# A change to a kernel

A Trainium2 kernel in raw Bass. Each change is traced through the code before it is run; then its result is given, and at the end why.

## The inputs

From the reference program:

~~~python
D_MODEL = 1024
BATCH = 1
SEQ = 256
DEPTH = 1
M_HEADS = 4
M_HEAD_DIM = D_MODEL // (2 * M_HEADS)
M_CHUNK = 64
CONV_W = 4
A_HEADS = 8
A_KV_GROUPS = 2
A_HPG = A_HEADS // A_KV_GROUPS
A_HEAD_DIM = D_MODEL // (2 * A_HEADS)
CMP_BLOCK = 32
CMP_STRIDE = 16
SEL_BLOCK = 64
SEL_TOP_N = 16
WINDOW = 512
Q_BLOCK = 128
FORCED_BONUS = 1e3
NUM_BUCKETS = 32
MAX_DISTANCE = 128
N_EXPERTS = 32
TOP_K = 4
D_EXPERT = D_MODEL
SWIGLU_LIMIT = 7.0
SWIGLU_ALPHA = 1.702
EXPERT_ROWS = 128
EPS = 1e-6
D_MIX = M_HEADS * M_HEAD_DIM + A_HEADS * A_HEAD_DIM
SPLIT_SIZES = (
    M_HEADS * M_HEAD_DIM,
    M_HEADS * M_HEAD_DIM,
    M_HEADS * M_HEAD_DIM,
    M_HEADS * M_HEAD_DIM,
    M_HEADS,
    M_HEADS,
    A_HEADS * A_HEAD_DIM,
    A_KV_GROUPS * A_HEAD_DIM,
    A_KV_GROUPS * A_HEAD_DIM,
    A_KV_GROUPS * A_HEAD_DIM,
    A_KV_GROUPS * A_HEAD_DIM,
    A_KV_GROUPS * A_HEAD_DIM,
    A_KV_GROUPS * A_HEAD_DIM,
    A_HEADS * 3,
)
D_IN = sum(SPLIT_SIZES)
IDX_DIM = 64
def setup_inputs(seed=0):
    out = dict(first_inputs(seed))
    for name, value in second_inputs(seed + 1).items():
        if name != "x":
            out[name + "_2"] = value
    return out
def setup_inputs(seed=0):
    import zlib
    import numpy as np
    out = dict(_drawn_inputs(seed))
    spreads = {}
    factors = {'g_post_ffn': 4.075,
     'pos_cmp_k': 200.0,
     'b_router': 4.311,
     'b_up': 8.0,
     'b_down': 8.0,
     'ada_b_2': 8.0,
     'q_norm_g_2': 8.0,
     'k_norm_g_2': 8.0,
     'idx_k_ln_g_2': 83.279,
     'idx_k_ln_b_2': 200.0,
     'conv_b_2': 8.0,
     'd_skip_2': 5.772,
     'ssm_norm_g_2': 3.676,
     'a_log_2': 29.384}
    for name, (base, spread) in spreads.items():
        noise = np.random.default_rng([zlib.crc32(name.encode()), seed]).standard_normal(out[name].shape)
        drawn = base * np.exp(spread * noise) if base else spread * noise
        out[name] = jnp.asarray(drawn.astype(out[name].dtype))
    for name, factor in factors.items():
        out[name] = (out[name] * factor).astype(out[name].dtype)
    return out
~~~

## The kernel

This version passes the check below. Parts that the changes do not touch are left out, as marked.

~~~python
import itertools
import math
from contextlib import ExitStack, nullcontext
import numpy as np
import concourse.bass as bass
from concourse import mybir
F32 = mybir.dt.float32
F32R = mybir.dt.float32r
BF16 = mybir.dt.bfloat16
I32 = mybir.dt.int32
ALU = mybir.AluOpType
ACT = mybir.ActivationFunctionType
AX = mybir.AxisListType
P = 128
SEQ = 256
TT = SEQ // P
D = 1024
KT = D // P
EPS = 1e-6
NEG = -1e30
MH, MD = 4, 128
AH, AD = 8, 64
CMP_BLOCK, CMP_STRIDE = 32, 16
NCMP = (SEQ - CMP_BLOCK) // CMP_STRIDE + 1
NBUCKET, MAXDIST = 32, 128
NE, TOPK = 32, 4
DE = D
LIMIT, ALPHA = 7.0, 1.702
QH, KVH, HD = 8, 2, 128
IH, ID = 4, 64
KEEP = min(256, SEQ // 4)
ROT, IROT = HD // 4, ID // 4
THETA = 500000.0
SH, SP, SG, SN = 32, 64, 4, 128
DI = SH * SP
XBC = DI + 2 * SG * SN
SLOTS = 5
RV = 3 * P - 1
def t5_bucket(dist):
    n = np.maximum(dist, 0)
    max_exact = NBUCKET // 2
    nf = np.maximum(n, 1).astype(np.float32)
    large = max_exact + (np.log(nf / np.float32(max_exact)) / np.float32(math.log(MAXDIST / max_exact))
                         * np.float32(NBUCKET - max_exact)).astype(np.int32)
    return np.where(n < max_exact, n, np.minimum(large, NBUCKET - 1))
C_ID, C_ONES, C_TRI, C_TRIS, C_ZERO, C_CM, C_CMT, C_IOTA = (i * P for i in range(8))
C_FREQ = 8 * P
C_VALC = C_FREQ + ROT // 2 + IROT // 2
C_SEL3 = C_VALC + TT * NCMP
C_LATER = C_SEL3 + NE
C_FLIP = C_LATER + P
C_PICK = C_FLIP + P
C_SUM4 = C_PICK + 1
C_W = C_SUM4 + 32
K_RV = 0
K_NEG = RV
K_W = 2 * RV
def shape_constants():
    c = np.zeros((P, C_W), np.float32)
    i, j = np.arange(P)[:, None], np.arange(P)[None, :]
    c[:, C_ID:C_ID + P] = i == j
    c[:, C_ONES:C_ONES + P] = 1
    c[:, C_TRI:C_TRI + P] = i <= j
    c[:, C_TRIS:C_TRIS + P] = i < j
    c[:, C_LATER:C_LATER + P] = i > j
    c[:, C_FLIP:C_FLIP + P] = i + j == P - 1
    c[:, C_CM:C_CM + P] = np.where(j <= i, 0, NEG)
    c[:, C_CMT:C_CMT + P] = np.where(i <= j, 0, NEG)
    c[:, C_IOTA:C_IOTA + P] = j
    for at, rot in ((C_FREQ, ROT), (C_FREQ + ROT // 2, IROT)):
        c[:, at:at + rot // 2] = np.power(np.float32(THETA), -(np.arange(0, rot, 2, dtype=np.float32) / np.float32(rot)))
    for t in range(TT):
        ok = CMP_STRIDE * np.arange(NCMP)[None, :] + CMP_BLOCK - 1 <= t * P + i
        c[:, C_VALC + t * NCMP:C_VALC + (t + 1) * NCMP] = ok
    c[:, C_PICK] = np.arange(P) % 32 == 0
    for r in range(P):
        c[r, C_SUM4 + 4 * (r // 16) + r % 4] = 1
    c[:, C_SEL3:C_SEL3 + NE] = np.arange(P)[:, None] % 32 == np.arange(NE)[None, :]
    k = np.zeros((NBUCKET, K_W), np.float32)
    dist = 2 * P - 1 - np.arange(RV)
    b = np.arange(NBUCKET)[:, None]
    k[:, K_RV:K_RV + RV] = (t5_bucket(dist)[None, :] == b) & (dist >= 0)[None, :]
    k[:, K_NEG:K_NEG + RV] = np.where(dist >= 0, 0, NEG)
    return c, k
R1 = {"c": (0, 8), "c_2": (8, 8), "g_pre_mix": (16, 8), "g_post_mix": (24, 8), "g_pre_ffn": (32, 8),
      "g_post_ffn": (40, 8), "norm_g_2": (48, 8), "ssm_norm_g_2": (56, 16), "conv_b_2": (72, 24)}
R2 = {"b_ada": (0, 48), "ada_b_2": (48, 24)}
N_POS = 2 * (CMP_BLOCK // 2)
R3 = {"conv_qk": (0, 32), "conv_w_2": (32, 96)}
COLS = {}
for base, rows in ((0, R1), (96, R2), (168 + N_POS, R3)):
    for name, (at, n) in rows.items():
        COLS[name] = (base + at, n)
# ... lines 94 to 100 stand in the diff
USE1 = [("mod", m) for m in range(4)]
USE1 += [("in", "qa"), ("in", "kv"), ("in", "tok"), ("mod", 4), ("mod", 5), ("in", "q"), ("mod", 6), ("mod", 7), ("in", "k"),
         ("mod", 8), ("in", "v"), ("mod", 9), ("mod", 10), ("mod", 11), ("in", "o")]
USE1 += [("out", 0), ("mod", 12), ("out", 1), ("mod", 13), ("mod", 14), ("mod", 15), ("mod", 16), ("mod", 17)]
N_OF = {use: n for n, use in enumerate(USE1)}
def slab_of(kind, which):
    if kind == "in":
        return ("w_in", 0, IN_PARTS[which])
    if kind == "out":
        return ("w_out", 0, [(0, 512 * which, 512)])
    return ("w_ada", 0, [(0, 512 * which, 512)]) if which < 12 else ("ada_w_2", 0, [(0, 512 * (which - 12), 512)])
SLABS1 = [slab_of(*use) for use in USE1]
P_Q, P_K, P_V, P_ZA, P_QI, P_KI, P_WI, P_ZS, P_XBC, P_DT, P_G = (
    0, 1024, 1280, 1536, 2560, 2816, 2880, 2884, 4932, 8004, 8036)
def halves(name, row, c0):
    return [(name, row, [(0, c0 + 256 * c, 256)]) for c in range(2)]
Z_G = [(P_ZS, P_G + D), (P_ZS + 512, P_G + D + 512), (P_ZS + 1024, P_G), (P_ZS + 1536, P_G + 512)]
UNITS2 = sum((halves("w_in_2", 0, c) for c in (P_Q, P_Q + 512, P_K)), [])
UNITS2 += [("w_in_2", 0, [(0, P_QI, 256)]), ("w_in_2", 0, [(0, P_QI + 256, 68), (68, P_DT, 32)])]
U_ZA = len(UNITS2)
UNITS2 += halves("w_in_2", 0, P_ZA)
U_XBC = len(UNITS2)
UNITS2 += sum((halves("w_in_2", 0, P_XBC + 512 * n) for n in range(6)), [])
UNITS2 += halves("w_in_2", 0, P_ZA + 512)
U_ZS = len(UNITS2)
UNITS2 += sum((halves("w_in_2", 0, c) for pair in Z_G for c in pair), [])
U_ATT = len(UNITS2)
UNITS2 += halves("w_branch_att_2", 0, 0) + halves("w_branch_att_2", 0, 512)
U_SSM = len(UNITS2)
UNITS2 += [("w_branch_ssm_2", 0, [(0, P * c, P)]) for c in range(KT)]
U_OUT = len(UNITS2)
UNITS2 += halves("w_out_2", 0, 0) + halves("w_out_2", 0, 512)
PLAIN = {0, 1, U_ZA - 1} | set(range(U_XBC, U_ZS - 2)) | {U_ATT, U_ATT + 1}
SPLIT = {u: s for s, u in enumerate(u for u in range(len(UNITS2)) if u not in PLAIN)}
SPLIT_UNIT = list(SPLIT)
RAWS, STAGES = 3, 3
BC = {"q_norm_g_2": (0, HD), "k_norm_g_2": (HD, HD), "idx_k_ln_g_2": (2 * HD, ID), "idx_k_ln_b_2": (2 * HD + ID, ID),
      "dt_bias_2": (2 * HD + 2 * ID, SH), "a_log_2": (2 * HD + 2 * ID + SH, SH), "d_skip_2": (2 * HD + 2 * ID + 2 * SH, SH)}
TWO_PI_HIGH = 6.28125
TWO_PI_LOW = 2 * math.pi - TWO_PI_HIGH
ROUNDER = 1.5 * 2 ** 23
class Steps:
    def __init__(self, order):
        self.order = order
        self.n = 0
        self.counts = {}
    def link(self, eng, ins):
        self.n += 1
        ins.then_inc(self.order, 1)
        eng.wait_ge(self.order, self.n)
    def done(self, eng, ins, sem):
        n = self.counts.get(sem.name, 0) + 1
        self.counts[sem.name] = n
        ins.then_inc(sem, 1)
        eng.wait_ge(sem, n)
def two_layers(nc, A, cst_in, c32_in, out):
    with ExitStack() as ctx:
        sems = {}
        def sb(name, shape, dt=F32, at=ctx):
            return at.enter_context(nc.sbuf_tensor(name, shape, dt))
        def sm(name):
            if name not in sems:
                sems[name] = nc.alloc_semaphore(name)
            return sems[name]
        def retire(names):
            nc.clear_and_free_semaphores([sems.pop(name) for name in names.split()])
            nc.all_engine_barrier()
        ps = ctx.enter_context(nc.psum_tensor("ps", [P, 8, 512], F32))
        cst = sb("cst", [P, C_W])
        cols = sb("cols", [P, NCOLS])
        ring_low = sb("ring_low", [P, 2, KT, 512])
        xT = sb("xT", [P, KT, SEQ])
        hT = sb("hT", [P, KT, SEQ])
        rstd = sb("rstd", [P, SEQ])
        mod = sb("mod", [P, 48])
        mod2 = sb("mod2", [P, 24])
        silc = sb("silc", [P, 2, KT])
        gain = sb("gain", [P, KT])
        wr = sb("wr", [P, KT, NE])
        br = sb("br", [1, NE])
        idn = cst[:, C_ID:C_ID + P]
        ones = cst[:, C_ONES:C_ONES + P]
        slots = [ring_low[:, i] for i in range(2)]
        def more_slots(name, n):
            stack = ctx.enter_context(ExitStack())
            ring_high = sb(name, [P, n - 2, KT, 512], at=stack)
            slots[2:] = [ring_high[:, i] for i in range(n - 2)]
# ... lines 188 to 201 left out
        def load_slab(sp, n, spec, stream=""):
            slot = n % len(slots)
            if n >= len(slots):
                sp.wait_ge(sm(f"{stream}slab_used"), n - len(slots) + 1)
            name, row, parts = spec
            for at, c0, w in parts:
                src = A[name][row:row + D, c0:c0 + w].rearrange("(k p) n -> p k n", p=P)
                sp.dma_start(slots[slot][:, :, at:at + w], src).then_inc(sm(f"{stream}slab_ready{slot}"), 16)
# ... lines 210 to 212 left out
        def load_unit(sp, u):
# ... lines 214 to 219 left out
            for at, c0, w in parts:
                tall = U_SSM <= u < U_OUT
                src = A[name][row:row + (DI if tall else D), c0:c0 + w].rearrange("(k p) n -> p k n", p=P)
# ... lines 223 to 230 left out
        def slab_count(specs, n):
            return 16 * sum(len(specs[m][2]) for m in range(n % len(slots), n + 1, len(slots)))
        def columns_by_tokens(pe, n, bank, src=None, first=True, last=True):
            src = hT if src is None else src
            for j in range(4):
                for k in range(KT):
                    mm = pe.matmul(ps[:, bank + j // 2, (j % 2) * SEQ:(j % 2 + 1) * SEQ],
                                   slots[n % len(slots)][:, k, j * P:(j + 1) * P], src[:, k, :],
                                   start=(first and k == 0), stop=(last and k == KT - 1), skip_group_check=not (first and last))
            return mm
        def half_slab(pe, n, j2, bank, src, come=None):
            for j in (2 * j2, 2 * j2 + 1):
                for k in range(KT):
                    if come and j == 0:
                        pe.wait_ge(sm(come), k + 1)
                    mm = pe.matmul(ps[:, bank, (j % 2) * SEQ:(j % 2 + 1) * SEQ], slots[n % len(slots)][:, k, j * P:(j + 1) * P],
                                   src[:, k, :], start=(k == 0), stop=(k == KT - 1))
            return mm
        def mod_row(pe, n, which, bank):
            for kk in range(2):
                for q in range(4):
                    k = 2 * q + kk
                    mm = pe.matmul(ps[32 * q:32 * q + 32, bank, :], silc[:, which, k:k + 1].to_broadcast([P, 32]),
                                   slots[n % len(slots)][:, k, :], start=(kk == 0), stop=(kk == 1))
# ... lines 255 to 270 left out
        def norm_squares(act, src, sq, tiles, after=None):
            for i, k in enumerate(tiles):
                if after:
                    act.wait_ge(sm(after[0]), after[1] + i + 1)
                S.done(act, act.activation(sq[:, k, :], src[:, k, :], ACT.Square), sm("sq_ready"))
        def norm_sums(pe, sq, bank, signal, ready, first, per=1):
            for k in range(KT):
                pe.wait_ge(sm(ready), first + k // per + 1)
                mm = pe.matmul(ps[:, bank, 0:SEQ], ones, sq[:, k, :], start=(k == 0), stop=(k == KT - 1))
            mm.then_inc(sm(signal), 1)
        def norm_rstd(dve, bank, after):
            dve.wait_ge(*after)
            V.done(dve, dve.tensor_scalar(rstd[:], ps[:, bank, 0:SEQ], 1.0 / D, EPS, ALU.mult, ALU.add), sm("mean_square"))
            dve.wait_ge(sm("rms_ready"), V.counts["mean_square"])
            V.link(dve, dve.reciprocal(rstd[:], rstd[:]))
        def norm_root(act, nth):
            act.wait_ge(sm("mean_square"), nth)
            S.done(act, act.activation(rstd[:], rstd[:], ACT.Sqrt), sm("rms_ready"))
        att = ctx.enter_context(ExitStack())
        TB = sb("TB", [P, AH, SEQ], at=att)
        room0 = sb("room0", [P, 2 * AH * SEQ], at=att)
        tbr = room0[:, AH * SEQ:].rearrange("p (s n) -> p s n", s=AH)
        relb = sb("relb", [NBUCKET, AH], at=att)
        qkT = sb("qkT", [P, 2 * MH, SEQ], at=att)
        mrow = sb("mrow", [P, 2, 512], at=att)
        mrows = sb("mrows", [P, P], at=att)
        vm = sb("vm", [P, TT, MH * MD], at=att)
        oT = sb("oT", [P, MH, SEQ], at=att)
        qaT = sb("qaT", [P, AH // 2, SEQ], at=att)
        tokz = sb("tokz", [P, TT, 288], at=att)
        kc4 = sb("kc4", [P, 4, SEQ], at=att)
        room1 = sb("room1", [P, 2 * AH * P], at=att)
        zc = sb("zc", [P, 4, SEQ + 3], at=att)
        wck = room0[:, 0:CMP_BLOCK // 2 * AD].rearrange("p (l e) -> p l e", l=CMP_BLOCK // 2)
        wcv = room1[:, 0:CMP_BLOCK // 2 * AD].rearrange("p (l e) -> p l e", l=CMP_BLOCK // 2)
        posT = cols[:, 168:168 + N_POS].rearrange("p (kind l) -> p kind l", kind=2)
        bgate = sb("bgate", [P, 8], at=att)
        gt = sb("gt", [P, TT, 8], at=att)
        lf = sb("lf", [P, TT, MH], at=att)
        nab = sb("nab", [P, TT, MH], at=att)
        F = sb("F", [P, TT, MH], at=att)
        aa = sb("aa", [P, TT, MH], at=att)
        nM = sb("nM", [P, TT, MH], at=att)
        em = sb("em", [P, TT, MH], at=att)
        den = sb("den", [P, TT, MH], at=att)
        L1 = sb("L1", [P, AH, SEQ], at=att)
        L0 = sb("L0", [P, AH, P], at=att)
        LM = sb("LM", [P, 4 * MH * P], at=att)
        LM1 = LM[:, 0:2 * MH * P].rearrange("p (h s) -> p h s", h=MH)
        LM0 = LM[:, 2 * MH * P:3 * MH * P].rearrange("p (h s) -> p h s", h=MH)
        WT1 = LM[:, 3 * MH * P:].rearrange("p (h s) -> p h s", h=MH)
        kin = sb("kin", [P, 2, CMP_BLOCK // 2, 2, NCMP], at=att)
        kvx = sb("kvx", [P, 2, SEQ], at=att)
        kcm = sb("kcm", [P, 2, NCMP], at=att)
        vcm = sb("vcm", [NCMP, 2, AD], at=att)
        ksw = sb("ksw", [P, 2, SEQ], at=att)
        Lc = sb("Lc", [P, TT, AH, NCMP], at=att)
        nmax = sb("nmax", [P, 5, TT, AH], at=att)
        esum = sb("esum", [P, 5, TT, AH], at=att)
        mix = hT
        WT0 = zc[:].rearrange("p j t -> p (j t)")[:, 0:MH * P * 2].rearrange("p (h t) -> p h t", h=MH)
        PT0 = room0[:].rearrange("p (b s t) -> p b s t", b=2, s=AH)
        PT1 = room1[:].rearrange("p (b s t) -> p b s t", b=2, s=AH)
        PcT = qkT[0:NCMP]
        xtok = L1[:].rearrange("p s n -> p (s n)").rearrange("p (t d) -> p t d", t=TT)
        first_rows = LM[:]
        sq = qkT[:]
        rows123 = kin[:].rearrange("p a l g i -> p (a l g i)")
        rows1, rows2, rows3 = rows123[0:96, 0:P], rows123[0:72 + N_POS, P:2 * P], rows123[:, 2 * P:3 * P]
        c32 = zc[:].rearrange("p j t -> p (j t)")[0:NBUCKET, 0:K_W]
        rv = kvx[:].rearrange("p k t -> p (k t)")[0:AH, 0:RV]
        UNITS = [(b, t) for b in range(2) for t in (1, 0)]
        HALVES1 = [(name, h) for name in INS for h in range(2)]
        ROUNDS = [[(b, t, s, q) for s in range(t + 1) for q in range(2)] for b, t in UNITS]
        TURN_BANK = [(3, 4, 3, 4), (5, 6), (3, 4, 5, 6), (3, 4), (3, 4, 3, 4)]
        ROUND_AT = [0, 4, 6, 10, 12, 16]
        def gate_of(c, t):
            return tokz[:, t, 264:288].rearrange("p (hh par c) -> p c par hh", hh=4, par=2)[:, c]
        with nc.Block() as block:
            @block.sync
            def _(sp):
                sp.dma_start(xtok, A["x"].rearrange("(t p) d -> p t d", p=P)).then_inc(sm("x_in"), 16)
                for n in range(N_OF["in", "o"] + 1 + SLOTS):
                    load_slab(sp, n, SLABS1[n])
            @block.gpsimd
            def _(pool):
                n = N_OF["in", "kv"]
                pool.wait_ge(sm(f"slab_ready{n % len(slots)}"), slab_count(SLABS1, n))
                pool.dma_start(bgate[:], bass.AP(A["b_gates"].tensor, 0, [[0, P], [1, 8]])).then_inc(sm("small_in"), 16)
                for par in range(2):
                    at = slice(64 * par, 64 * par + 64)
                    every = bass.ds(par, CMP_BLOCK // 2, step=2)
                    for dst, name in ((wck, "w_cmp_k"), (wcv, "w_cmp_v")):
                        pool.dma_start(dst[at, :, :], A[name][every].rearrange("l d e -> d l e")).then_inc(sm("small_in"), 16)
                pool.wait_ge(sm("cst_in"), 16)
                pool.dma_start(y_dram[0:TOTAL, :].rearrange("(p a) d -> p a d", p=P),
                               cst[:, 0:D].unsqueeze(1).to_broadcast([P, TOTAL // P, D])).then_inc(sm("rows_filled"), 16)
                pool.dma_start(wr[:], A["w_router"].rearrange("(k p) e -> p k e", p=P)).then_inc(sm("router_in"), 16)
                pool.dma_start(br[:], A["b_router"]).then_inc(sm("router_in"), 16)
                for m in range(4, 12):
                    mod_row_send(pool, m, 4)
                pool.wait_ge(sm("rows_filled"), 16)
            @block.scalar
            def _(act):
                act.dma_start(cst[:], cst_in).then_inc(sm("cst_in"), 16)
                for rows, where in ((rows1, R1), (rows2, R2), (rows3, R3)):
                    for vec, (at, n) in where.items():
                        act.dma_start(rows[at:at + n, :], A[vec]).then_inc(sm("rows_in"), 16)
                for kind, name in enumerate(("pos_cmp_k", "pos_cmp_v")):
                    for par in range(2):
                        at = 72 + CMP_BLOCK // 2 * kind
                        act.dma_start(rows2[at:at + CMP_BLOCK // 2, 64 * par:64 * par + 64],
                                      A[name][bass.ds(par, CMP_BLOCK // 2, step=2)]).then_inc(sm("rows_in"), 16)
                act.dma_start(relb[:], A["rel_bias"]).then_inc(sm("c32_in"), 16)
                act.dma_start(c32, c32_in).then_inc(sm("c32_in"), 16)
                act.wait_ge(sm("cols_ready"), 1)
                S.done(act, act.activation(silc[:].rearrange("p a k -> p (a k)"), cols[:, 0:16], ACT.Exp, scale=-1.0),
                       sm("c_exp"))
                act.wait_ge(sm("x_ready"), 2)
                norm_squares(act, xT, sq, range(KT))
                act.wait_ge(sm("rv_ready"), 1)
                act.dma_start(rv_dram, rv).then_inc(sm("rv_stored"), 16)
                def first_row_copy(n):
                    act.wait_ge(sm("slab_used"), n + 1)
                    S.done(act, act.activation(first_rows[:, n * 512:(n + 1) * 512], ps[:, n, :], ACT.Copy), sm("mod_row_ready"))
                first_row_copy(0)
                first_row_copy(1)
                norm_root(act, 1)
                act.wait_ge(sm("rv_stored"), 16)
                for par in range(2):
                    src = bass.AP(rv_dram.tensor, rv_dram.offset + par * RV, [[1, P], [2 * RV, AH // 2], [1, SEQ]])
                    act.dma_start(tbr[:, par * 4:par * 4 + 4, :], src).then_inc(sm("tb_in"), 16)
                first_row_copy(2)
                first_row_copy(3)
                for k in range(KT):
                    act.wait_ge(sm("h_scaled"), k + 1)
                    act.activation(hT[:, k, :], hT[:, k, :], ACT.Identity, bias=mod[:, k:k + 1]).then_inc(sm("h_ready"), 1)
                def take(i):
                    name, h = HALVES1[i]
                    if h:
                        act.wait_ge(sm("slab_used"), N_OF["in", name] + 1)
                    else:
                        act.wait_ge(sm("in_half"), i // 2 + 1)
                    src = ps[:, i % 2, :]
                    if name in ("v", "tok"):
                        dst, src = (vm[:, h, :], src) if name == "v" else (tokz[:, h, :], src[:, 0:288])
                    else:
                        src = src.rearrange("p (j t) -> p j t", j=2)
                        dst = {"q": zc[:, 2 * h:2 * h + 2, 3:], "k": zc[:, 2 * h:2 * h + 2, 3:], "o": oT[:, 2 * h:2 * h + 2, :],
                               "qa": qaT[:, 2 * h:2 * h + 2, :], "kv": kc4[:, 2 * h:2 * h + 2, :]}[name]
                    S.done(act, act.activation(dst, src, ACT.Sigmoid if name == "o" else ACT.Copy), sm("in_taken"))
                def swap(dst, first, signal):
                    for k in range(2):
                        for half in range(2):
                            act.dma_start(dst[64 * half:64 * half + 64, k, :],
                                          kc4[64 - 64 * half:128 - 64 * half, first + k, :]).then_inc(sm(signal), 16)
                def table_copy(half):
                    act.wait_ge(sm("tb_flipped"), half + 1)
                    S.done(act, act.activation(TB[:, 4 * half:4 * half + 4, :].rearrange("p s n -> p (s n)"),
                                               bank2(3 + 2 * half), ACT.Copy), sm("tb_ready"))
                def exps(u):
                    b, t = UNITS[u]
                    act.wait_ge(sm("logits_ready"), u + 1)
                    L = L1 if t else L0
                    for sl in range(AH):
                        ins = act.activation(L[:, sl, :], L[:, sl, :], ACT.Exp, bias=nmax[:, b, t, sl:sl + 1],
                                             accum_out=esum[:, b, t, sl:sl + 1])
                    S.done(act, ins, sm("exp_ready"))
                def turned(u, first, last):
                    for r in range(first, last):
                        act.wait_ge(sm("p_turned"), ROUND_AT[u] + r + 1)
                        src = ps[:, TURN_BANK[u][r], :]
                        if u == 4:
                            t, q = divmod(r, 2)
                            dst, src = PcT[:, 4 * q:4 * q + 4, t * P:(t + 1) * P], src[0:NCMP]
                        else:
                            b, t, s, q = ROUNDS[u][r]
                            dst = PT0[:, b, 4 * q:4 * q + 4, t * P:(t + 1) * P] if s == 0 else PT1[:, b, 4 * q:4 * q + 4, :]
                        S.done(act, act.activation(dst, src.rearrange("p (q t) -> p q t", q=4), ACT.Copy), sm("pt_ready"))
                take(0)
                take(1)
                take(2)
                swap(kvx, 0, "kvx_in")
                table_copy(0)
                take(3)
                swap(ksw, 2, "ksw_in")
                table_copy(1)
                take(4)
                take(5)
                S.done(act, act.activation(tokz[:, :, 264:288], tokz[:, :, 264:288], ACT.Sigmoid), sm("gates_ready"))
                act.wait_ge(sm("nab_ready"), 1)
                S.link(act, act.activation(nab[:], nab[:], ACT.Exp))
                S.done(act, act.activation(nab[:], nab[:], ACT.Ln, bias=1.0), sm("ln_ready"))
                mod_row_copy(act, N_OF["mod", 4], 4, 4, 2)
                exps(0)
                take(6)
                exps(1)
                mod_row_copy(act, N_OF["mod", 5], 5, 4, 2)
                turned(0, 0, 2)
                act.wait_ge(sm("running_max"), 1)
                for h in range(MH):
                    act.activation(LM1[:, h, :], LM1[:, h, :], ACT.Exp, bias=nM[:, 1, h:h + 1])
                    ins = act.activation(LM0[:, h, :], LM0[:, h, :], ACT.Exp, bias=nM[:, 0, h:h + 1])
                S.done(act, ins, sm("decay_ready"))
                act.wait_ge(sm("em_in"), 1)
                S.done(act, act.activation(em[:], em[:], ACT.Exp, scale=-1.0), sm("em_ready"))
                take(7)
                turned(0, 2, 4)
                turned(1, 0, 2)
                mod_row_copy(act, N_OF["mod", 6], 6, 4, 2)
                exps(2)
                act.wait_ge(sm("conv_ready"), 1)
                take(8)
                mod_row_copy(act, N_OF["mod", 7], 7, 4, 2)
                take(9)
                act.wait_ge(sm("lc_ready"), 1)
                S.done(act, act.activation(Lc[:], Lc[:], ACT.Exp), sm("ec_ready"))
                exps(3)
                for m in range(2):
                    act.wait_ge(sm("conv_ready"), m + 1)
                    S.done(act, act.activation(qkT[:, 4 * m:4 * m + 4, :], qkT[:, 4 * m:4 * m + 4, :], ACT.Silu),
                           sm("qk_ready"))
                take(10)
                mod_row_copy(act, N_OF["mod", 8], 8, 4, 2)
                turned(2, 0, 4)
                take(11)
                mod_row_copy(act, N_OF["mod", 9], 9, 4, 2)
                turned(3, 0, 2)
                mod_row_copy(act, N_OF["mod", 10], 10, 4, 2)
                take(12)
                act.wait_ge(sm("w_turned"), 1)
                S.link(act, act.activation(WT0.rearrange("p h t -> p (h t)"), bank2(5), ACT.Copy))
                S.done(act, act.activation(WT1.rearrange("p h t -> p (h t)"), ps[:, 7, :], ACT.Copy), sm("wt_ready"))
                turned(4, 0, 2)
                mod_row_copy(act, N_OF["mod", 11], 11, 4, 2)
                take(13)
                turned(4, 2, 4)
            @block.tensor
            def _(pe):
# ... lines 510 to 516 stand in the diff
                    if name in ("v", "tok"):
                        w = 512 if name == "v" else 288
                        for k in range(KT):
                            mm = pe.matmul(ps[:, i % 2, 0:w], hT[:, k, h * P:(h + 1) * P], slots[n % len(slots)][:, k, 0:w],
                                           start=(k == 0), stop=(k == KT - 1))
                    else:
                        mm = half_slab(pe, n, h, i % 2, hT, None if i else "h_ready")
                    mm.then_inc(sm("slab_used" if h else "in_half"), 1)
                def mod(m):
                    n = N_OF["mod", m]
                    pe.wait_ge(sm(f"slab_ready{n % len(slots)}"), slab_count(SLABS1, n))
                    pe.wait_ge(sm("mod_row_ready"), m)
                    mod_row(pe, n, 0, 2)
                def flip(part):
                    pe.wait_ge(sm("tb_in"), 32)
                    for i in range(4):
                        mm = pe.matmul(ps[:, 3 + 2 * part + i // 2, (i % 2) * SEQ:(i % 2 + 1) * SEQ],
                                       cst[:, C_FLIP:C_FLIP + P], tbr[:, 4 * part + i, :], start=True, stop=True)
                    mm.then_inc(sm("tb_flipped"), 1)
                def scores(u):
                    b, t = UNITS[u]
                    w = (t + 1) * P
                    for hh, par in itertools.product(range(4), range(2)):
                        rows = slice(64 * par, 64 * par + 64)
                        k = kc4[rows, 2 + b, 0:w] if hh // 2 == par else ksw[rows, b, 0:w]
                        at = (4 * par + hh) * w
                        mm = pe.matmul(ps[:, 3 + at // 512, at % 512:at % 512 + w], qaT[rows, hh, t * P:(t + 1) * P], k,
                                       start=True, stop=True)
                    mm.then_inc(sm("scored"), 1)
                def turn(u, first, last):
                    for r in range(first, last):
                        dst = ps[:, TURN_BANK[u][r], :]
                        for i in range(4):
                            if u == 4:
                                t, q = divmod(r, 2)
                                mm = pe.transpose(dst[0:NCMP, i * P:(i + 1) * P], Lc[:, t, 4 * q + i, :], idn)
                            else:
                                b, t, s, q = ROUNDS[u][r]
                                L = L1 if t else L0
                                mm = pe.transpose(dst[:, i * P:(i + 1) * P], L[:, 4 * q + i, s * P:(s + 1) * P], idn)
                        mm.then_inc(sm("p_turned"), 1)
                pe.wait_ge(sm("cst_in"), 16)
                pe.wait_ge(sm("rows_in"), 16 * (len(R1) + len(R2) + 4 + len(R3)))
                for rows, n, at in ((rows1, 96, 0), (rows2, 72 + N_POS, 96), (rows3, 128, 168 + N_POS)):
                    mm = pe.transpose(ps[:, 4, at:at + n], rows, cst[0:n, C_ID:C_ID + n])
                mm.then_inc(sm("rows_turned"), 1)
                pe.wait_ge(sm("x_in"), 16)
                for k in range(KT):
                    for t in range(TT):
                        mm = pe.transpose(ps[:, k // 2, (k % 2) * SEQ + t * P:(k % 2) * SEQ + (t + 1) * P],
                                          xtok[:, t, k * P:(k + 1) * P], idn)
                    if k % 4 == 3:
                        mm.then_inc(sm("x_turned"), 1)
                pe.wait_ge(sm("c32_in"), 32)
                pe.matmul(ps[0:AH, 6, 0:RV], relb[:], c32[:, K_RV:K_RV + RV], start=True, stop=True)\
                    .then_inc(sm("rv_summed"), 1)
                pe.wait_ge(sm("silc_ready"), 1)
                pe.wait_ge(sm("x_ready"), 2)
                for n in range(5):
                    if n < 4:
                        pe.wait_ge(sm(f"slab_ready{n % len(slots)}"), slab_count(SLABS1, n))
                        mod_row(pe, n, 0, n)
                    if n == 1:
                        norm_sums(pe, sq, 7, "x_summed", "sq_ready", 0)
                    if n > 0:
                        pe.wait_ge(sm("mod_row_ready"), n)
                        for k in range(4 * n - 4, 4 * n):
                            mm = pe.matmul(ps[:, 4, k:k + 1], first_rows[:, k * P:(k + 1) * P],
                                           cst[:, C_PICK:C_PICK + 1], start=True, stop=True)
                mm.then_inc(sm("mod_turned"), 1)
                half(0)
                half(1)
                half(2)
                flip(0)
                half(3)
                flip(1)
                half(4)
                half(5)
                mod(4)
                pe.wait_ge(sm("ksw_in"), 64)
# ... lines 597 to 883 left out
        raw = [half for slot in slots for half in (slot[:, 0:4].rearrange("p k n -> p (k n)"), slot[:, 4:8].rearrange("p k n -> p (k n)"))] \
# ... lines 885 to 893 left out
        def load_up(sp, e, k, sem):
            src = A["w_up"][bass.ds(e, 1), k * P:(k + 1) * P, :].rearrange("a p n -> p (a n)")
            sp.dma_start(raw[k], src).then_inc(sem, 16)
        def load_down(sp, e, d, sem):
            src = A["w_down"][bass.ds(e, 1), 2 * d * P:2 * (d + 1) * P, :].rearrange("a (f p) n -> p (a f) n", p=P)
            sp.dma_start(raw[UPS + d].rearrange("p (f n) -> p f n", f=2), src).then_inc(sem, 16)
        with ExitStack() as pe_:
# ... lines 901 to 920 left out
            last_slab = {n % len(slots): n for n in range(len(SLABS1))}
            two = lambda a, i: a[:, 2 * i:2 * i + 2, :].rearrange("p k t -> p (k t)")
            with nc.Block() as block:
                @block.sync
                def _(sp):
                    for n in range(N_OF["in", "o"] + 1 + SLOTS, len(SLABS1)):
                        load_slab(sp, n, SLABS1[n])
                    sp.dma_start(bdn[:], A["b_down"]).then_inc(sm("bdn_in"), 16)
                    for part in range(3):
                        sp.dma_start(b3[NE * part:NE * part + NE, :], A["b_up"]).then_inc(sm("b3_in"), 16)
# ... lines 931 to 944 left out
                def _(pe):
                    def mod(m, bank):
                        n = N_OF["mod", m]
                        pe.wait_ge(sm(f"slab_ready{n % len(slots)}"), slab_count(SLABS1, n))
# ... lines 949 to 951 left out
                    for i in range(2):
                        n = N_OF["out", i]
                        pe.wait_ge(sm(f"slab_ready{n % len(slots)}"), slab_count(SLABS1, n))
# ... lines 955 to 1028 left out
                def _(act):
                    S.done(act, act.activation(rstd[:, 0:1], cst[:, C_ONES:C_ONES + 1], ACT.Sqrt), sm("root_there"))
                    def take(i):
                        act.wait_ge(sm("slab_used"), N_OF["out", i] + 1)
# ... lines 1033 to 1039 left out
                    mod_row_copy(act, N_OF["mod", 12], 12, 12, 6)
                    take(1)
                    norm_root(act, 2)
                    mod_row_copy(act, N_OF["mod", 13], 13, 12, 7)
                    mod_row_copy(act, N_OF["mod", 14], 14, 12, 6)
# ... lines 1045 to 1048 left out
                    mod_row_copy(act, N_OF["mod", 15], 15, 12, 7)
# ... lines 1050 to 1053 left out
                    mod_row_copy(act, N_OF["mod", 16], 16, 12, 6)
# ... lines 1055 to 1061 left out
                    mod_row_copy(act, N_OF["mod", 17], 17, 12, 4)
# ... lines 1063 to 1464 left out
        def unit_by_tokens(pe, u, bank_of):
# ... lines 1466 to 1468 left out
            for t in range(TT):
                for i, (a, x, k) in enumerate(todo):
# ... lines 1471 to 1473 left out
        def unit_by_columns(pe, u, bank, src, srcs, groups=(range(KT),), come=None):
            unit_ready(pe, u)
            for j in range(2):
                todo = [(g, a, x, k) for g in range(len(groups)) for a, x in terms(u, src, srcs) for k in groups[g]]
                for i, (g, a, x, k) in enumerate(todo):
# ... lines 1479 to 1497 left out
        if True:
            with nc.Block() as block:
# ... lines 1500 to 1504 left out
                def _(act):
                    for name, (at, w) in BC.items():
                        act.dma_start(bc[:, at:at + w], bass.AP(A[name].tensor, 0, [[0, P], [1, w]]))\
                            .then_inc(sm("bc_in"), 16)
                    with nc.allow_non_contiguous_dma("256 positions"):
                        act.dma_start(pos[:], A["positions_2"].rearrange("(t p) a -> p (t a)", p=P)).then_inc(sm("pos_in"), 16)
# ... lines 1511 to 1866 left out
        with ExitStack() as pj:
# ... lines 1868 to 1892 left out
            with nc.Block() as block:
                @block.gpsimd
                def _(pool):
                    pool.wait_ge(sm("xs_turned"), 2)
                    for i, (c, g) in enumerate(PAIRS):
# ... lines 1898 to 1908 left out
                def _(act):
# ... lines 1910 to 1922 left out
                    for i, (c, g) in enumerate(PAIRS):
# ... lines 1924 to 1946 left out
                def _(pe):
# ... lines 1948 to 1952 left out
                    for i, (t, q) in enumerate(TURNS):
# ... lines 1954 to 1974 left out
                    def fill(f):
                        if 2 <= f < 18:
                            pe.wait_ge(sm("fill_taken"), f - 1)
                        elif f >= 18:
# ... lines 1979 to 1989 left out
                    for i, (c, g) in enumerate(PAIRS):
# ... lines 1991 to 2013 left out
                def _(dve):
# ... lines 2015 to 2026 left out
                    for i, (c, g) in enumerate(PAIRS):
# ... lines 2028 to 2080 left out
        with ExitStack() as pk:
# ... lines 2082 to 2086 left out
            with nc.Block() as block:
# ... lines 2088 to 2098 left out
                def _(pe):
# ... lines 2100 to 2116 left out
                    for c in range(KT):
# ... lines 2118 to 2122 left out
                        for i, (a, x, k) in enumerate(todo):
# ... lines 2124 to 2126 left out
                    def out_unit(c, groups):
                        u = U_OUT + c
                        unit_ready(pe, u)
                        for g, ks in enumerate(groups):
                            pe.wait_ge(sm("ml_ready"), 3 if len(groups) == 2 and g == 0 else 4)
                            todo = [(a, x, k) for a, x in terms(u, None, (inh, inl)) for k in ks]
                            for j in range(2):
                                for i, (a, x, k) in enumerate(todo):
# ... lines 2135 to 2222 left out
def flat_inputs(inputs, ascontiguous):
    shapes = {
        "x": (SEQ, D), "c": (8, P), "c_2": (8, P), "w_ada": (D, 6 * D), "b_ada": (48, P), "g_pre_mix": (8, P),
        "g_post_mix": (8, P), "g_pre_ffn": (8, P), "g_post_ffn": (8, P), "w_in": (D, -1), "b_gates": (1, 8),
# ... lines 2227 to 2252 left out
~~~

## The check

Each version is built for the chip and then run in the instruction-level simulator with its race detector on. The run must end, and the outputs must be finite and agree with the reference within bounds. A version can fail by a data race, a semaphore race, a deadlock, NaN or inf, wrong values, a read of memory that it has not written, or a refusal by the build. The simulator fills memory that was never written with NaN and refuses most reads of bytes that still belong to an earlier tile.

## Change 1, to the kernel above

~~~diff
--- before.py
+++ after.py
@@ -94,7 +94,7 @@
 NCOLS = 168 + N_POS + 128
 Z_Q, Z_K, Z_V, Z_O, Z_IF, Z_QA, Z_KC, Z_VC, Z_KS, Z_VS, Z_KW, Z_VW, Z_GA = (
     0, 512, 1024, 1536, 2048, 2056, 2568, 2696, 2824, 2952, 3080, 3208, 3336)
-IN_PARTS = {"qa": [(0, Z_QA, 512)], "kv": [(0, Z_KC, 384), (384, Z_KW, 128)],
+IN_PARTS = {"qa": [(0, Z_QA, 256), (256, Z_QA + 256, 256)], "kv": [(0, Z_KC, 384), (384, Z_KW, 128)],
             "tok": [(0, Z_IF, 8), (8, Z_VS, 128), (136, Z_VW, 128), (264, Z_GA, 24)],
             "q": [(0, Z_Q, 512)], "k": [(0, Z_K, 512)], "v": [(0, Z_V, 512)], "o": [(0, Z_O, 512)]}
 INS = list(IN_PARTS)
@@ -510,7 +510,9 @@
                 def half(i):
                     name, h = HALVES1[i]
                     n = N_OF["in", name]
-                    if h == 0:
+                    if i < 2:
+                        pe.wait_ge(sm(f"slab_ready{n % len(slots)}"), slab_count(SLABS1, n) - 16 * (1 - h))
+                    elif h == 0:
                         pe.wait_ge(sm(f"slab_ready{n % len(slots)}"), slab_count(SLABS1, n))
                     if i >= 2:
                         pe.wait_ge(sm("in_taken"), i - 1)
~~~

### Trace

1. Hunk 1 changes `IN_PARTS["qa"]` from one part of 512 columns to two: slab columns 0:256 from `Z_QA` and 256:512 from `Z_QA + 256`. This reaches `SLABS1[4]`, the number of DMAs in `load_slab`, and every `slab_count` on that slot. Hunk 2 changes `half(i)` on the tensor engine. For i = 0 and 1 it waits on `slab_ready{slot}` for `slab_count - 16 * (1 - h)`; for i ≥ 2 the wait is as before.

2. Are the source columns right? The old part read 2056 to 2567. The new ones read 2056 to 2311 into 0:256 and 2312 to 2567 into 256:512. They are contiguous and disjoint, and give the same bytes in the same places. Destinations are `slots[slot][:, :, at:at + w]`, inside a 512-wide slot. Runs of 256 fp32 are 1 KiB, and 128 partitions times 8 k gives 1024 runs per DMA, 64 per engine. Shapes are legal.

3. Which slot and which counts? `USE1` begins with four `mod` entries, then qa is n = 4, kv 5, tok 6, mod4 7, mod5 8, q 9. The call to `more_slots` for this phase is left out; `SLOTS = 5` and the loader's `range(N_OF["in", "o"] + 1 + SLOTS)` indicate five slots. Then qa sits in slot 4, and `slab_count(SLABS1, 4)` sums m = 4 only: 16 * 2 = 32. Next on this slot is n = 9 (q), 16 * (2 + 1) = 48, then n = 14 (mod 8), 64. These follow from `len(specs[m][2])`, so the extra 16 is carried through. The last trips of the loop use the same formula. The pool's wait is for kv, whose parts are untouched.

4. Can a later slab's increments enter the qa wait? Slab 9 is issued only after `sp.wait_ge(sm("slab_used"), 9 - 5 + 1)`, that is 5. `half(0)` increments `in_half`; `half(1)` raises `slab_used` for n = 4 after its own wait. So slab 9 cannot supply any count to either qa wait. That closes the reuse side: only qa's two DMAs matter.

5. Does `half(0)` read only the first part? `half_slab(pe, n, 0, ...)` has j = 0, 1, with columns `j * P:(j + 1) * P`, hence 0:256. `half(1)` has j = 2, 3, hence 256:512. The column split matches the parts. With h = 0 the wait is 32 - 16 = 16; with h = 1 it is 32, the full count of both. `half(1)` is therefore safe.

6. Does reaching 16 mean that the first DMA landed? The sync engine issues, with no wait in between, `sp.dma_start(...).then_inc(sm("slab_ready4"), 16)` twice: DMA A into 0:256 and DMA B into 256:512. Both can be in flight and both count on one semaphore. The Trainium skill's DMA page says that each participating engine posts its own +1 and that completion is not FIFO per issuing engine; it names two in-flight DMAs sharing a semaphore as a case in which a wait passes before the earlier one has landed. With 128 partitions outermost, k can be 16. Eight engines finishing A and B give 16 while eight engines' share of A is missing. Value 16 can thus be met by a mix, or by B alone if B completed first.

7. Could another wait cover A before `half(0)`? The preceding tensor waits are for `slab_ready0` to `slab_ready3` and `mod_row_ready`; inside the matmuls comes `h_ready`. All of these concern slabs 0 to 3, x and hT. None follows from DMA A's completion. In practice A is likely old by then, but that is timing, not an edge. The suspicion stands: the wait at 16 is ambiguous, and the reads of columns 0:256 rest on it.

8. Remaining places: for i = 0 and 1 there is no `in_taken` wait, before or after, since banks 0 and 1 are first used here for the qa halves. The earlier use of those banks is closed by `mod_row_ready`, waited to 4 in the loop. For i ≥ 2, `elif h == 0` keeps the full waits. The added wait in `half(1)` asks for 32, which the two DMAs do supply, so nothing hangs.

9. Values would likely be right on an ordinary schedule, and the counts reach their totals. The fault is that a partial wait on a semaphore shared by two unordered DMAs does not identify which increments met it. The unordered read of slot 4 is its consequence, so a data race report is the second candidate. The forecast is a semaphore race on `slab_ready4` at `half(0)`.

Verdict before the run: it fails with a semaphore race (chance of passing: 7 in 100).

### Result

The version failed with a semaphore race.

~~~text
SemaphoreRace: PE (I-542) waits for semaphore $108 slab_ready4 >= 16, which can be met by SP (I-57) (incremented it to 16) and also by SP (I-58) (incremented it to 32): on hardware the wait may pass after either.
~~~

## Trying a fix

Step 6 found it: I-57 and I-58 are the two qa DMAs of `load_slab`, adding 16 each to `slab_ready4`, and I-542 is the wait of `half(0)` for 16. The second increment must be ordered after the first, which a wait on the sync engine between the parts supplies without another semaphore or changed totals.

~~~diff
--- before.py
+++ after.py
@@ -207,4 +207,6 @@
             for at, c0, w in parts:
                 src = A[name][row:row + D, c0:c0 + w].rearrange("(k p) n -> p k n", p=P)
+                if parts is IN_PARTS["qa"] and at:
+                    sp.wait_ge(sm(f"{stream}slab_ready{slot}"), slab_count(SLABS1, n) - 16)
                 sp.dma_start(slots[slot][:, :, at:at + w], src).then_inc(sm(f"{stream}slab_ready{slot}"), 16)
         low_flat = ring_low[:].rearrange("p s k n -> p (s k n)")
~~~

The second qa DMA is issued only once `slab_ready4` holds 16, which the first alone can supply, so the wait of `half(0)` identifies columns 0:256 and `half(1)` still waits for 32. The new wait depends on a DMA already issued, so it adds no deadlock cycle. It holds the sync engine before the second part and slab 5. The totals stay 32, 48 and 64. The main remaining risk is a fault that the first report hid in left-out lines. Chance of passing: 93 in 100.

The patched version passed the check.

The run confirms that one wait on the sync engine removes the race; nothing was run on a chip. The patch cures it with more order than needed: the second qa part, slab 5 and the slabs after it are issued only once the first part has landed, which gives up their overlap with it. "The second increment must be ordered after the first" is too strong: a semaphore of its own for the first part would do.

## Why change 1 failed

The simulator's message names both increments that can end the wait. The rule that decides: a wait for at least a count may leave uncounted an increment that could fill the count in place of a counted one only if that increment is ordered after the wait, or after the increments that the wait counted. The second qa DMA's was neither. Before the change qa was one DMA, and `half(0)` waited for its full 16. A chip could multiply by columns 0:256 before all have landed.

The trace in hindsight. The forecast was right, and step 6 decided it by asking which increments can make 16. Step 3 is false in "n = 14 (mod 8)": in `USE1`, mod 8 is n = 13 and n = 14 is v; the count of 64 holds. Step 7 is false in "The preceding tensor waits are for `slab_ready0` to `slab_ready3` and `mod_row_ready`": the engine also waits for `cst_in`, `rows_in`, `x_in`, `c32_in`, `silc_ready`, `x_ready` and `sq_ready`. None of them follows from qa's DMAs.

Step 3 took five slots from an unseen call; the name `slab_ready4` confirms slot 4. Step 4 rests on left-out increments of `slab_used` for slabs 0 to 3. The unordered read named in step 9 is absent from the patched version, since only the first part's DMA can bring the count to 16.

To carry over. When a load is split into two DMAs so that a consumer can start on the first part, check that only that part's DMA can meet the early wait: give it its own semaphore, or order the second DMA's increment after the first DMA has landed or after the early wait. A partial count that two DMAs in flight share does not identify the part.
